# A change to a kernel

A Trainium2 kernel in raw Bass. Each change is traced through the code before it is run; then its result is given, and at the end why.

## The inputs

From the reference program:

~~~python
D_MODEL = 1024
BATCH = 1
SEQ = 512
DEPTH = 2
D_RNN = 1024
RNN_BLOCKS = 16
RNN_BLOCK = D_RNN // RNN_BLOCKS
CONV_WIDTH = 4
LRU_C = 8.0
N_HEADS = 16
QK_NOPE = 64
QK_ROPE = 32
V_HEAD = 64
Q_LORA = 384
KV_LORA = 256
ROPE_THETA = 10000.0
Q_BLOCK = 128
D_MIX = N_HEADS * V_HEAD
IN_WIDTH = 2 * D_RNN + Q_LORA + KV_LORA + QK_ROPE + 2 * D_MIX
D_FF = 3 * D_MODEL
FFN_CONV_WIDTH = 3
ALPHA = (2 * DEPTH) ** 0.25
BETA = (8 * DEPTH) ** -0.25
EPS = 1e-6
NEG_INF = -1e30
HY_WIDTH = D_MODEL // 4
HY_GROUPS = 4
ATT_WIDTH = D_MODEL // 2
ATT_HEADS = 4
ATT_HEAD_DIM = ATT_WIDTH // (2 * ATT_HEADS)
POOL_WINDOWS = (2, 4, 8, 16)
POOL_WIDTH = D_MODEL - HY_WIDTH - ATT_WIDTH
POOL_GROUP = POOL_WIDTH // len(POOL_WINDOWS)
IN_WIDTH_2 = 3 * HY_WIDTH + 3 * ATT_WIDTH + POOL_WIDTH
ROPE_THETA_2 = 500000.0
ROPE_DIM = ATT_HEAD_DIM // 4
HY_EMB = 33
HY_BANDS = (HY_EMB - 1) // 2
HY_FILTER_HIDDEN = 64
HY_DECAY_TARGET = 1e-2
HY_FAST_DECAY = 0.3
HY_SLOW_DECAY = 1.5
HY_SHIFT = 0.0
def setup_inputs(seed=0):
    out = dict(first_inputs(seed))
    for name, value in second_inputs(seed + 1).items():
        if name != "x":
            out[name + "_2"] = value
    return out
def setup_inputs(seed=0):
    import zlib
    import numpy as np
    out = dict(_drawn_inputs(seed))
    spreads = {}
    factors = {'gx_b': 8.0,
     'ga_b': 27.099,
     'q_norm_g': 8.0,
     'kv_norm_g': 8.0,
     'ffn_conv_b': 3.672,
     'hy_conv_b_2': 3.948,
     'hy_fb1_2': 6.194,
     'hy_freq1_2': 5.392,
     'hy_fb2_2': 4.656,
     'hy_freq2_2': 5.101,
     'att_lq1_2': 7.924,
     'att_lk1_2': 5.522,
     'att_lk2_2': 11.13,
     'att_subln_g_2': 3.466,
     'pool_b_2': 7.706,
     'pool_scale_2': 4.454,
     'moe_bgc_2': 7.952,
     'moe_bgf_2': 25.298,
     'ple_bg_2': 26.165,
     'att_lq2_2': 4.401}
    for name, (base, spread) in spreads.items():
        noise = np.random.default_rng([zlib.crc32(name.encode()), seed]).standard_normal(out[name].shape)
        drawn = base * np.exp(spread * noise) if base else spread * noise
        out[name] = jnp.asarray(drawn.astype(out[name].dtype))
    for name, factor in factors.items():
        out[name] = (out[name] * factor).astype(out[name].dtype)
    return out
~~~

## The kernel

This version passes the check below. Parts that the changes do not touch are left out, as marked.

~~~python
from contextlib import ExitStack
from itertools import product
import numpy as np
import concourse.bass as bass
from concourse import mybir
F32 = mybir.dt.float32
F32R = mybir.dt.float32r
I32 = mybir.dt.int32
ALU = mybir.AluOpType
ACT = mybir.ActivationFunctionType
AXX = mybir.AxisListType.X
ds = bass.ds
P = 128
S = 512
D = 1024
# ... lines 16 to 23 left out
FC = FF // P
# ... lines 25 to 60 left out
    at, out = 0, {}
# ... lines 62 to 71 left out
        self.sem, self.n, self.off = sem, 0, 0
# ... lines 73 to 93 left out
    def at(self, name, kb, shape, dt=F32):
        size = int(np.prod(shape[1:])) * 4
        off = self.base + int(kb * 1024)
        assert off + size <= self.end, (name, off + size - self.end)
        return self.nc.alloc_sbuf_tensor_at(name, shape, dt, offset=off)
class Shared:
    def __init__(self, nc, mem, ps):
        self.ps = ps
# ... lines 102 to 109 left out
        self.eps = mem.at("eps", 207.0625, [P, 4])
# ... lines 111 to 115 left out
def split_unit(g, nc, sem, sh, slot, split_slot, n, apart=None):
# ... lines 117 to 165 left out
def unit_products(pe, nc, sem, sh, xh, xl, bank, n, parity, first=True, last=True, ready=None, order=range(8), apart=None):
# ... lines 167 to 169 left out
        if ready is not None and k in ready:
            pe.wait_ge(sem[ready[k][0]], ready[k][1])
        mm = three(nc, bank, wh[:, k, :], wl[:, k, :], xh[:, k, :], xl[:, k, :],
                   first and k == order[0], last and k == order[-1])
    mm.then_inc(sem["unit_done"], 1)
def two_units(pe, nc, sem, sh, xh, xl, banks, n, parity, ready, order=tuple(range(C8)), at_first=1):
# ... lines 176 to 185 left out
    def at(name, value):
        return value + layer * per_layer[name]
    return at
def shifted_norm(nc, sem, sh, r, z0, x0, t0, ident, ones_c, ones_d, eps, eps_copy, gain, shift, sqb, sqa, za, tk, of_x):
    ps, z, xh, xl = sh.ps, sh.z, sh.xh, sh.xl
# ... lines 191 to 278 left out
    class Scalar:
        def residual(self, act, m):
            if m:
                act.wait_ge(sem["t_taken"], t0 + m)
            nc.scalar.activation(ps_res, xh[:, m, :], ACT.Copy, scale=ALPHA).then_inc(sem["t_ready"], 1)
        def root_there(self, act):
            nc.scalar.activation(eps_copy, eps, ACT.Sqrt).then_inc(sem["sqrt_there"], 1)
        def squares(self, act, m):
# ... lines 287 to 291 left out
            nc.scalar.activation(sqb[:, m % 2, :], z[:, m, :], ACT.Square).then_inc(sem["sq_part"], 1)
        def root(self, act):
            act.wait_ge(sem["var_ready"], r + 1)
            nc.scalar.activation(std, var, ACT.Sqrt, bias=eps).then_inc(sem["std_there"], 1)
        def normalise(self, act):
            for k in range(C8):
                act.wait_ge(sem["zn_ready"], r * C8 + k + 1)
                nc.scalar.activation(xh[:, k, :], z[:, k, :], ACT.Identity, scale=gain(k), bias=shift(k))
                nc.scalar.activation(z[:, k, :], z[:, k, :], ACT.Identity, scale=gain(k), bias=shift(k)).then_inc(sem["xa_ready"], 1)
# ... lines 301 to 314 left out
def entry_sums(nc, sem, sh, r, x0, ident, ones_d, bias, shift_b, eps, sqb, sqa, tk):
    ps, z = sh.ps, sh.z
    ps_bias, ps_sums, ps_sq, ps_sq7, ps_delta = ps[:, 7, 256:256 + C8], ps[:, 1, 0:4 * C8], ps[:, 3, 0:4], ps[:, 2, 0:4], ps[:, 4, :]
    delta, square, var, std, rstd, part = (tk[:, n, :] for n in range(6))
    class Tensor:
        def mean_bias(self, pe):
            nc.tensor.matmul(ps_bias, ones_d, bias, start=True, stop=True).then_inc(sem["bias_mm"], 1)
# ... lines 322 to 355 left out
    class Scalar:
        def rows(self, act, gain, zn):
            def square(k):
# ... lines 359 to 361 left out
                nc.scalar.activation(sqb[:, k % 2, :], z[:, k, :], ACT.Square).then_inc(sem["sq_part"], 1)
# ... lines 363 to 370 left out
            nc.scalar.activation(std, var, ACT.Sqrt, bias=eps).then_inc(sem["std_there"], 1)
# ... lines 372 to 381 left out
def entry_norm(nc, sem, sh, ident, par, g0, b0, tk):
    ps, z, xh, xl = sh.ps, sh.z, sh.xh, sh.xl
# ... lines 384 to 397 left out
    def scalar(act):
        for k in range(C8):
# ... lines 400 to 402 left out
            nc.scalar.activation(z[:, k, :], z[:, k, :], ACT.Identity, scale=g, bias=b).then_inc(sem["xa_ready"], 1)
# ... lines 404 to 419 left out
def first_block(nc, mem, sh, d_x, d_pos, d_cst, d_w, d_gw, d_par, d_par2):
    with ExitStack() as ctx:
        ps, xh, xl = sh.ps, sh.xh, sh.xl
        at = mem.at
# ... lines 424 to 453 left out
        cst, ones_d, eps, par2, tk, apart_next = sh.cst, sh.ones_d, sh.eps, sh.par2, sh.tk, sh.apart
# ... lines 455 to 474 left out
        sem, sem_range = sems(nc, ctx, names)
# ... lines 476 to 511 left out
        with nc.Block() as block:
# ... lines 513 to 551 left out
            def _(g):
                nc.gpsimd.memset(ones_d[:, :], 1.0 / D).then_inc(sem["consts"], 1)
                nc.gpsimd.memset(ones_c[:, :], 1.0 / P).then_inc(sem["consts"], 1)
                nc.gpsimd.memset(eps[:, 3:4], EPS1).then_inc(sem["consts"], 1)
                nc.gpsimd.memset(eps[:, 0:1], LN_EPS).then_inc(sem["consts"], 1)
                nc.gpsimd.memset(eps[:, 1:2], 1e-6).then_inc(sem["consts"], 1)
# ... lines 558 to 594 left out
            def _(pe):
                pe.sem_inc(sem["unit_done"], SPLIT)
                for layer in range(DEPTH):
# ... lines 598 to 700 left out
                    def weigh(p):
                        pe.wait_ge(sem["pt_ready"], at("pt_ready", 6 * p + 6))
                        for j in range(4):
                            for i in range(2):
                                h = 2 * p + i
                                mm = nc.tensor.matmul(ps[64 * i:64 * i + 64, 5, j * P:S], vals[:, j, h * VH:h * VH + VH],
                                                      pt[:, i, PT_KEYS[j]:PT_KEYS[j] + (4 - j) * P], start=(j == 0), stop=(j == 3),
                                                      skip_group_check=True)
# ... lines 709 to 808 left out
            def _(act):
                act.dma_start(sh.ring[:, 0, :], d_w[0:1].rearrange("a p n -> p (a n)")).then_inc(sem["first_in0"], 16)
                act.wait_ge(sem["first_in0"], 16)
                nc.scalar.activation(sh.wh[:, 0, :, :].rearrange("p a b -> p (a b)"), sh.ring[:, 0, :], ACT.Copy).then_inc(sem["first_hi0"], 1)
                for k in range(C8):
                    act.wait_ge(sem[f"x_in{k // 2}"], 16)
                    nc.scalar.activation(xh[:, k, :], sh.z[:, k, :], ACT.Copy).then_inc(sem["first_xh"], 1)
# ... lines 816 to 818 left out
                for layer in range(DEPTH):
                    at = counts(layer, PER1)
                    act.wait_ge(sem["abs_ready"], at("abs_ready", 1))
                    nc.scalar.activation(lru[:, 1, :], lru[:, 0, :], ACT.Exp, scale=-1.0).then_inc(sem["expl_ready"], 1)
                    for u in range(U_X):
                        act.wait_ge(sem["unit_done"], at("unit_done", SPLIT + u + 1))
                        nc.scalar.activation(lat[:, u, :], ps[:, u % 4, :], ACT.Copy).then_inc(sem["lat_evac"], 1)
# ... lines 826 to 830 left out
                    for n in range(4):
                        nc.scalar.activation(kt[64:96, n // 2, n % 2, :], tmp[64:96, 0, :], ACT.Copy).then_inc(sem["kpe_ready"], 1)
                    def rnn_gates(p):
# ... lines 834 to 854 left out
                        nc.scalar.activation(m2(p), av[:, p, :], ACT.Square).then_inc(sem["a_ready"], 1)
                    for m in range(C8):
                        act.wait_ge(sem["unit_done"], at("unit_done", SPLIT + U_X + m + 1))
                        nc.scalar.activation(rnn_in[:, m, :], ps[:, x_bank(m), :], ACT.Identity, scale=col(layer, "conv_w", 3 * C8 + m),
                                             bias=col(layer, "conv_b", m)).then_inc(sem["x_tap"], 1)
                        if m == 0:
                            for n, (bank, width) in enumerate(((4, KVC * P), (5, QC * P))):
                                act.wait_ge(sem["lat_mm"], at("lat_mm", n + 1))
                                nc.scalar.activation(stat[:, n, :], ps[:, bank, :], ACT.Sqrt, scale=float(D) / width,
                                                     bias=eps[:, 3:4]).then_inc(sem["lat_std"], 1)
# ... lines 865 to 878 left out
                    for p in range(PAIRS):
                        act.wait_ge(sem["m2_ready"], at("m2_ready", p + 1))
                        nc.scalar.activation(m2(p), m2(p), ACT.Sqrt).then_inc(sem["mu_ready"], 1)
# ... lines 882 to 885 left out
                    def evac_q(h, bank):
# ... lines 887 to 890 left out
                        nc.scalar.activation(qt[0:64, h % 2, :], ps[0:64, bank, :], ACT.Copy, scale=SCALE1).then_inc(sem["qn_ready"], 1)
                    def evac_k(p):
                        act.wait_ge(sem["k_mm"], at("k_mm", p + 1))
                        nc.scalar.activation(kt[0:64, p % 2, 0, :], ps[0:64, 7, :], ACT.Copy)
                        nc.scalar.activation(kt[0:64, p % 2, 1, :], ps[64:P, 7, :], ACT.Copy).then_inc(sem["k_ready"], 1)
# ... lines 896 to 919 left out
                    for p in range(PAIRS):
# ... lines 921 to 931 left out
                        nc.scalar.activation(tb[:, :], ps[:, 6, :], ACT.Tanh, scale=0.5).then_inc(sem["gb_sig"], 1)
                        evac_pt(h + 1)
                        act.wait_ge(sem["unit_done"], at("unit_done", SPLIT + gate_unit(p, 1) + 1))
                        nc.scalar.activation(tga[:, :], ps[:, 7, :], ACT.Tanh, scale=0.5).then_inc(sem["ga_sig"], 1)
# ... lines 936 to 945 left out
                    with act.Fori(0, FC // 4) as i:
                        for j in range(4):
                            f = i * 4 + j
                            act.wait_ge(sem["ff_done"], at("ff_done", HEAD + (f - 1 if j else f)))
                            for half in range(2):
                                act.wait_ge(sem["unit_done"], at("unit_done", SPLIT + f * 2 + (U_UP + half + 1)))
                                nc.scalar.activation(taps[:, j % 2, half, :], ps[:, 2 * j + half, :], ACT.Identity,
                                                     scale=col(layer, "ffw", f + (2 * 2 * FC + half * FC)),
                                                     bias=col(layer, "ffb", f + half * FC)).then_inc(sem["ff_tap"], 1)
# ... lines 955 to 967 left out
            def _(dve):
# ... lines 969 to 991 left out
                for layer in range(DEPTH):
# ... lines 993 to 1096 left out
                    def row_max(h):
                        c = h % 4 * 4
                        def top(b):
                            at_ = SCORE_AT[b]
                            V.reduce_max(small[:, 1, c + b:c + b + 1], ps[:, SCORE_BANK[b], at_:at_ + (b + 1) * P], AXX, negate=True
                                         ).then_inc(sem["nmax_ready"], 1)
                        for b in (3, 2):
                            dve.wait_ge(sem["s_mm"], at("s_mm", 4 * h + 4 - b))
                            own = ps[:, SCORE_BANK[b], b * P:b * P + P]
                            step.step(dve, V.tensor_tensor(own, own, mask, ALU.add))
                            top(b)
                        dve.wait_ge(sem["s_mm"], at("s_mm", 4 * h + 4))
                        for b in (0, 1):
                            at_ = SCORE_AT[b] + b * P
                            own = ps[:, SCORE_BANK[b], at_:at_ + P]
                            step.step(dve, V.tensor_tensor(own, own, mask, ALU.add))
                        top(0)
                        top(1)
# ... lines 1115 to 1201 left out
HW, AW, PW = D // 4, D // 2, D // 4
AHEADS = 4
HYC, AC, PC = HW // P, AW // P, PW // P
# ... lines 1205 to 1233 left out
PAR2, NPAR2 = columns([("hw", 9 * HYC), ("hb", 3 * HYC), ("fb1", 1), ("fr1", 1), ("fb2", 1), ("fr2", 1),
                       ("bias", HYC), ("lq1", 1), ("lq2", 1), ("lk1", 1), ("lk2", 1), ("lam0", 1), ("lam1", 1),
                       ("sub_g", 1), ("pool_b", PC), ("pool_s", PC), ("in_g", C8), ("in_b", C8), ("ln1_g", C8),
                       ("ln1_b", C8), ("ple_b", C8), ("rbias", 20), ("fw1", FH), ("fw2", FH), ("fw3", 2 * HW),
                       ("poolw", PC * P), ("router", C8 * 20)])
# ... lines 1239 to 1241 left out
TAB, NTAB = columns([("z", S), ("win", 4 * HW), ("trig", 2 * S), ("icnt", PC * S)])
PADW = 8
HALVES = list(range(8, 16)) + list(range(8)) + list(range(16, 32))
def turns_of(n, k, of):
    return len(range(k, n, of))
# ... lines 1247 to 1253 stand in the diff
        "o_mm2": 4 * AHEADS, "o_sc": 4 * AHEADS, "o_sq": 4 * AHEADS, "o_std": AHEADS, "o_nrm": AHEADS, "ot_mm": AHEADS,
        "att_done": AHEADS, "router_ready": 1, "logit_mm": 1, "logits": 1, "route_mm": 1, "r_max": 2, "r_exp": 2,
        "picks": 1, "rank_mm": 1, "slot_mm": 1, "slots": 1, "spare_ready": 1, "idx_ready": 1, "half_ready2": 1, "xrow_mm": 8,
# ... lines 1257 to 1264 left out
def second_block(nc, mem, sh, sems_before, d_cst, d_tab, d_w, first_unit, d_par, d_p, d_pw, d_rt, d_eu, d_ed, xrows, ypicks, out):
    with ExitStack() as ctx:
# ... lines 1267 to 1273 stand in the diff
        win = at_("win", 76, [P, 4, HW])
        hy = at_("hy", 80, [P, 3 * HYC, S])
        qk = at_("qk", 92, [P, 2 * AC, S])
# ... lines 1277 to 1281 left out
        icnt = at_("icnt", 132, [P, PC, S])
        emb = at_("emb", 136, [P, S])
        rhs3_h = at_("rhs3_h", 148, [P, 4, 3 * HW], F32R)
        rhs3_l = at_("rhs3_l", 160, [P, 4, 3 * HW], F32R)
        ys_h = at_("ys_h", 148, [P, 2 * NF, HW], F32R)
        folded = at_("folded", 156, [P, NF, HW])
        ys_l = at_("ys_l", 160, [P, 2 * NF, HW], F32R)
        yfull = [at_("yfull0", 188, [P, 2, 2, HW]), at_("yfull1", 168, [P, 2, 2, HW])]
        pool = at_("pool", 172, [P, PC, S + 2 * PADW])
        pacc = at_("pacc", 176.25, [P, PC, S + 2 * PADW])
        pw = at_("pw", 180.5, [P, 2, S + 2 * PADW])
        spec = at_("spec", 172, [P, 8, S])
# ... lines 1294 to 1308 left out
        apart, par, ones_d, eps, tk1 = sh.apart, sh.par2, sh.ones_d, sh.eps, sh.tk
# ... lines 1310 to 1314 left out
        earlier = at_("earlier", 154.75, [P, 5 * EXPERTS])
# ... lines 1316 to 1338 left out
        hid = at_("hid", 192, [P, 2, S])
        tmp = at_("tmp2", 196, [P, 2, S])
        cst = at_("cst2", 204.625, [P, NCST2])
        ones = at_("ones2", 205.75, [P, P])
        small = at_("small2", 206.75, [P, 2, 12])
        headv = at_("headv", 206.875, [P, 2, 16])
        lamt = at_("lamt", 207, [P, 8])
        half_b = at_("half_b2", 207.09375, [P, C8])
        ones_c = at_("ones_c2", 206.25, [P, P])
        sqb = at_("sqb2", 148, [P, 2, S])
        sqa = at_("sqa2", 152, [P, S])
# ... lines 1350 to 1356 stand in the diff
                 "router_ready", "logit_mm", "logits", "route_mm", "r_max", "r_exp", "picks", "rank_mm", "slot_mm", "slots", "spare_ready", "idx_ready", "half_ready2",
                 "rt_in", "xrow_mm", "xrow_evac", "xrow_out", "xg_in0", "xg_in1", "xgt_mm", "xgt_lo", "xgt_hi",
                 "ew_up0", "ew_up1", "ew_up2", "ew_dn0", "ew_dn1", "ew_dn2", "es_up0", "es_up1", "es_dn0", "es_dn1", "e_hi", "e_lo", "up_mm", "silu", "hact", "hactt_mm", "hactt",
                 "dn_half", "dn_mm", "y_lo", "y_hi", "y_out0", "y_out1", "yg_in0", "yg_in1", "yg_in2", "yg_in3", "zt_mm", "zt_taken",
                 "tk_mean", "tk_sq", "tk_std", "tk_norm", "xt_mm", "pg_sig", "pp_done", "pt_hi", "pt_lo", "pq_mm", "pq_evac", "stored", "in_rstd", "in_rows", "consts"])
        sem, sem_range = sems(nc, ctx, names)
# ... lines 1363 to 1376 left out
            first = t // 2 + 2 * P * (t % 2)
            return slice(first, first + 2 * P - 1, 2)
        def recips(n):
# ... lines 1380 to 1385 stand in the diff
        PLE_BANK, PLE_FILL = (3, 2, 7, 3), {0: (0,), 1: (1,), 2: range(2, 2 * PLE_EARLY)}
        LAST_FIRST = (6, 7, 0, 1, 2, 3, 4, 5)
        entry = entry_norm(nc, sem, sh, sh.cst[:, 0:P], par, PAR2["in_g"][0], PAR2["in_b"][0], tk1)
        norms = [shifted_norm(nc, sem, sh, layer, (1 + layer) * C8, (1 + 2 * layer) * C8, layer * C8, ident, ones_c[:, :], ones_d[:, :],
                              eps[:, 0:1], eps[:, 2:3], lambda k: col("ln1_g", k), lambda k: col("ln1_b", k),
                              sqb, sqa[:, :], za[:, :], tk1, False) for layer in range(DEPTH)]
        nc.all_engine_barrier(sems_to_clear=range(min(sem_range.start, sems_before.start), max(sem_range.stop, sems_before.stop)))
        with nc.Block() as block:
            @block.sync
            def _(sp):
                for layer in range(DEPTH):
# ... lines 1397 to 1402 left out
                    sp.dma_start(icnt[:, :, :], d_tab[:, a:a + w].rearrange("p (a n) -> p a n", a=PC)).then_inc(sem["tab_in"], 16)
# ... lines 1404 to 1416 left out
                    sp.wait_ge(sem["s_mm2"], at("s_mm2", 4 * AHEADS))
# ... lines 1418 to 1455 left out
            def _(g):
                step = Count(sem["pool_step"])
                g.sem_inc(sem["w_split"], SPLIT + 1)
                g.sem_inc(sem["w_hi"], 1)
                nc.gpsimd.memset(ones[:, :], 1.0).then_inc(sem["consts"], 1)
                nc.gpsimd.memset(ones_c[:, :], 1.0 / P).then_inc(sem["consts"], 1)
                for layer in range(DEPTH):
                    at = counts(layer, PER2)
                    nc.gpsimd.memset(pool[:, :, :], 0.0).then_inc(sem["pool_zero"], 1)
# ... lines 1465 to 1567 left out
            def _(pe):
                pe.sem_inc(sem["unit_done"], SPLIT)
                for layer in range(DEPTH):
                    at = counts(layer, PER2)
                    T = nc.tensor
# ... lines 1573 to 1585 left out
                    for n in range(2 * AC):
# ... lines 1587 to 1589 left out
                        if n == 0:
                            pe.wait_ge(sem["par_in2"], at("par_in2", 16))
                            pe.wait_ge(sem["tab_in"], at("tab_in", 32))
                            pe.wait_ge(sem["pool_in"], at("pool_in", PC))
# ... lines 1594 to 1598 left out
                            T.matmul(ps[:, 7, 0:2], ones[:, :], lamt[:, 0:2], start=True, stop=True).then_inc(sem["lam_mm"], 1)
# ... lines 1600 to 1604 left out
                        if n == 2 * AC - 2:
                            pe.wait_ge(sem["sine"], at("sine", 2))
                        if n >= 2 * AC - 2:
                            filters(n - (2 * AC - 2))
                    for q in range(AC):
# ... lines 1610 to 1613 left out
                        for kk, t in [(kk, t) for t in range(4) for kk in range(2)] if q == 0 else product(range(2), range(4)):
                            k, tok = 2 * q + kk, slice(t * P, t * P + P)
                            if q == 0 and kk == 0:
                                pe.wait_ge(sem["cos_done"], at("cos_done", 2 * AC - 3 + t))
                            mm = three(nc, ps[:, t, :], xh[:, k, tok], xl[:, k, tok], flat(sh.wh, n, kk), flat(sh.wl, n, kk),
                                       k == 0, k == 7, skip_group_check=True)
                        mm.then_inc(sem["unit_done"], 1)
# ... lines 1621 to 1628 stand in the diff
                            pe.wait_ge(sem["spec_evac"], at("spec_evac", 2 * NF - 5 + j))
                        unit(ps[:, 6 + j % 2, :], hy_unit(j), hy_unit(j) % 2)
                    def values_out():
                        pe.wait_ge(sem["hy_v"], at("hy_v", HYC))
                        for c in range(HYC):
                            for t in range(4):
                                mm = T.transpose(ps[:, 6 + c, t * P:t * P + P], hy[:, 4 + c, tokens(t)], ident)
                            mm.then_inc(sem["vt_mm"], 1)
                    def spectra(n):
                        q, part, parity = n // 4, n // 2 % 2, n % 2
                        u = V_DFT + q
                        if n == 0:
                            pe.wait_ge(sem["kf_done"], at("kf_done", 2))
                            pe.wait_ge(sem["vt_ready"], at("vt_ready", HYC))
# ... lines 1643 to 1652 left out
                    def inverse(q):
                        n = V_IDFT + q
                        if q == 0:
                            pe.wait_ge(sem["ys_ready"], at("ys_ready", NG))
                            pe.wait_ge(sem["hy_ready"], at("hy_ready", 3 * HYC))
# ... lines 1658 to 1666 left out
                    def scores(n):
# ... lines 1668 to 1670 left out
                        if b == 0:
                            pe.wait_ge(sem["st_lo"], at("st_lo", h + 1))
                        qh, ql, kh, kl = stacks[h]
                        for i, (q, k) in enumerate(((qh, kh), (ql, kh), (qh, kl))):
                            for c in range(2):
                                own = slice(64 * c, 64 * c + 64)
                                mm = T.matmul(ps[:, 2 * (n % 2) + c, :], q[own, b * P:b * P + P], k[own, :], start=i == 0, stop=i == 2,
                                              skip_group_check=True)
                        mm.then_inc(sem["s_mm2"], 1)
                    def turn(n):
# ... lines 1681 to 1683 left out
                        else:
                            pe.wait_ge(sem["pool_done"], at("pool_done", PC))
                        if n >= 7 and n % 4 == 3:
                            pe.wait_ge(sem["ot_taken"], at("ot_taken", (n - 3) // 4))
                        for j in range(4):
                            mm = T.transpose(ps[:, 4, j * P:j * P + P], pexp[:, n % 2, 0, j * P:j * P + P], ident)
                        mm.then_inc(sem["t_mm2"], 1)
                    def weigh(n):
                        h = n // 4
                        pe.wait_ge(sem["at_ready"], at("at_ready", n + 1))
                        if n:
                            pe.wait_ge(sem["o_sq"], at("o_sq", n))
                        for j in range(4):
                            mm = T.matmul(ps[:, 5, 0:P], att[:, n % 2, j * P:j * P + P], v4[:, j, h * P:h * P + P],
                                          start=(j == 0), stop=(j == 3))
                        mm.then_inc(sem["o_mm2"], 1)
                    def turn_out(h):
                        pe.wait_ge(sem["o_nrm"], at("o_nrm", h + 1))
                        pe.wait_ge(sem["at_ready"], at("at_ready", 4 * AHEADS if h == AHEADS - 1 else 4 * h + 7))
# ... lines 1703 to 1719 stand in the diff
                                 ).then_inc(sem["poolm_mm"], 1)
                    hyena_unit(1)
                    for n in range(4 * AHEADS):
                        turn(n)
                        if n + 2 < 4 * AHEADS:
# ... lines 1725 to 1730 stand in the diff
                            spectra(2 * (n - DFT_AT[0]))
                        if n in IDFT_AT:
                            inverse(IDFT_AT.index(n))
# ... lines 1734 to 1738 left out
                        if IDFT_AT.count(n) > 1:
                            inverse(IDFT_AT.index(n) + 1)
                    pe.wait_ge(sem["p_ready2"], at("p_ready2", 8 * AHEADS))
                    mix_order = [6, 7, 2, 3, 4, 0, 1, 5]
                    def out_pair(chunks, units=(0, 1)):
                        for m in units:
                            for k in chunks:
                                mm = three(nc, ps[:, m + 2, :], sh.wh[:, m, k, :], sh.wl[:, m, k, :], mix_h[:, k, :], mix_l[:, k, :],
                                           k == mix_order[0], k == mix_order[-1], skip_group_check=True)
                            if k == mix_order[-1]:
                                mm.then_inc(sem["unit_done"], 1)
                    pe.wait_ge(sem["att_done"], at("att_done", AHEADS - 1))
# ... lines 1751 to 1758 left out
                    pe.wait_ge(sem["att_done"], at("att_done", AHEADS))
# ... lines 1760 to 1901 left out
            def _(act):
                for layer in range(DEPTH):
                    at = counts(layer, PER2)
                    A = nc.scalar.activation
# ... lines 1906 to 1917 left out
                    def filter_sin(n):
                        act.wait_ge(sem["angle"], at("angle", n + 1))
                        A(hid[0:FH, n, :], hid[0:FH, n, :], ACT.Sin).then_inc(sem["sine"], 1)
                    act.wait_ge(sem["pool_zero"], at("pool_zero", 1))
                    for n in range(PC):
                        act.wait_ge(sem["unit_done"], at("unit_done", SPLIT + V_POOL + n + 1))
                        A(pool[:, n, PADW:PADW + S], ps[:, 6 + n, :], ACT.Copy).then_inc(sem["pool_in"], 1)
                    for n in range(2 * AC):
                        act.wait_ge(sem["unit_done"], at("unit_done", SPLIT + V_QK + n + 1))
                        A(qk[:, n, :], ps[:, n % 4, :], ACT.Copy, scale=0.125 if n < AC else 1.0).then_inc(sem["proj_evac2"], 1)
                        if n == 1:
                            act.wait_ge(sem["lam_mm"], at("lam_mm", 1))
                            A(lamt[:, 2:4], ps[:, 7, 0:2], ACT.Exp).then_inc(sem["lam_exp"], 1)
# ... lines 1931 to 1934 left out
                    def stack_high(h):
                        qh, _, kh, _ = stacks[h]
                        act.wait_ge(sem["qk_ready"], at("qk_ready", AC + h + 1))
                        if h == 2:
                            act.wait_ge(sem["st_lo"], at("st_lo", 2))
                        if h == 3:
                            act.wait_ge(sem["st_lo"], at("st_lo", 3))
                            act.wait_ge(sem["s_mm2"], at("s_mm2", 4))
                        A(qh[:, :], qk[:, h, :], ACT.Copy)
                        A(kh[:, :], qk[:, AC + h, :], ACT.Copy).then_inc(sem["st_hi"], 1)
                    stack_high(0)
                    stack_high(1)
                    stack_high(2)
# ... lines 1948 to 1955 stand in the diff
                    def values_high(c):
                        act.wait_ge(sem["vt_mm"], at("vt_mm", c + 1))
                        A(rhs3_h[:, :, HW + c * P:HW + c * P + P], ps[:, 6 + c, :].rearrange("p (t e) -> p t e", e=P), ACT.Copy
                          ).then_inc(sem["vt_hi"], 1)
                    def expo(n):
# ... lines 1961 to 1963 left out
                        for c in range(2):
                            A(pexp[:, n % 2, c, :], ps[:, 2 * (n % 2) + c, :], ACT.Exp,
                              bias=small[:, n % 2, 2 + c:3 + c], accum_out=small[:, n % 2, 4 + c:5 + c]
                              ).then_inc(sem["p_ready2"], 1)
                    def evac_at(n):
                        act.wait_ge(sem["t_mm2"], at("t_mm2", n + 1))
                        if n >= 2:
                            act.wait_ge(sem["o_mm2"], at("o_mm2", n - 1))
                        A(att[:, n % 2, :], ps[:, 4, :], ACT.Copy).then_inc(sem["at_ready"], 1)
                    def head_out(n):
                        h, b = n // 4, n % 4
                        act.wait_ge(sem["o_mm2"], at("o_mm2", n + 1))
                        if b == 0 and h >= 2:
# ... lines 1977 to 1994 stand in the diff
                    for n in range(4 * AHEADS):
                        evac_at(n)
                        if n + 2 < 4 * AHEADS:
# ... lines 1998 to 2000 left out
                        if n == VT_AT:
                            values_high(0)
                            values_high(1)
# ... lines 2004 to 2009 stand in the diff
                    norm.residual(act, 0)
                    norm.root_there(act)
                    for m in range(C8):
# ... lines 2013 to 2015 left out
                        if m == 2:
                            act.wait_ge(sem["p_in"], at("p_in", 32))
                            A(early_ph[:, :, :], early_p[:, :, :], ACT.Copy, scale=0.5).then_inc(sem["pt_hi"], 1)
                            A(early_wh[:, :, :], early_w[:, :, :], ACT.Copy).then_inc(sem["pt_hi"], 1)
                    def ple_evac(m):
                        act.wait_ge(sem["pq_mm"], at("pq_mm", m + 1))
                        A(spec[:, m, :], ps[:, PLE_BANK[m], :], ACT.Copy).then_inc(sem["pq_evac"], 1)
# ... lines 2023 to 2028 left out
                    A(pT_h[:, :, :], pT[:, :, :], ACT.Copy, scale=0.5).then_inc(sem["pt_hi"], 1)
                    A(late_wh[:, :, :], late_w[:, :, :], ACT.Copy).then_inc(sem["pt_hi"], 1)
                    act.wait_ge(sem["half_ready2"], at("half_ready2", 1))
                    def rows_evac(n):
                        act.wait_ge(sem["xrow_mm"], at("xrow_mm", n + 1))
                        t, half = n // 2, n % 2
                        A(xr[:, t, half * S:half * S + S], ps[:, 4 + half, :], ACT.Copy).then_inc(sem["xrow_evac"], 1)
# ... lines 2036 to 2038 left out
                    for m in range(C8):
# ... lines 2040 to 2043 left out
                        A(to, ps[:, m % 4, :], ACT.Tanh, scale=0.5, bias=half_b[:, m:m + 1]).then_inc(sem["pg_sig"], 1)
                        if m == 1:
                            act.wait_ge(sem["logit_mm"], at("logit_mm", 1))
                            A(logits[:, :], ps[:, 6, :], ACT.Copy).then_inc(sem["logits"], 1)
                            rows_evac(0)
                        if m == RANK_AT:
                            act.wait_ge(sem["r_max"], at("r_max", 1))
                            A(rtr[:, 1, :, 0:4], rtr[:, 1, :, 0:4], ACT.Exp).then_inc(sem["r_exp"], 1)
                            act.wait_ge(sem["r_max"], at("r_max", 2))
                            A(rtr[:, 6, :, 0:1], rtr[:, 6, :, 0:1], ACT.Exp).then_inc(sem["r_exp"], 1)
                        for n in ROWS_AT.get(m, ()):
                            rows_evac(n)
                    def weights_high(j, parts):
# ... lines 2057 to 2062 left out
                        for u in parts:
# ... lines 2064 to 2066 left out
                            A(ew_h[:, n % HI_SLOTS, :], ew[:, b, u * D:u * D + D], ACT.Copy).then_inc(sem["e_hi"], 1)
# ... lines 2068 to 2072 left out
                    def y_evac(j):
# ... lines 2074 to 2076 left out
                        A((y_b if j % 2 else y_a)[:, 0:S], ps[:, 5, :], ACT.Copy).then_inc(sem["y_lo"], 1)
                    weights_high(0, range(UP_PARTS))
                    turn_evac(0)
                    for j in range(TILES):
# ... lines 2081 to 2085 left out
                        A(sil[:, :], ps[:, 2 + j % 2, 0:DE], ACT.Silu).then_inc(sem["silu"], 1)
# ... lines 2087 to 2094 left out
                    for c in range(4):
# ... lines 2096 to 2099 left out
                        A(tk[:, 3, c:c + 1], tk[:, 2, c:c + 1], ACT.Sqrt, scale=1.0 / D, bias=eps[:, 0:1]).then_inc(sem["tk_std"], 1)
                    if layer + 1 < DEPTH:
                        act.wait_ge(sem["par_in2"], at("par_in2", 32))
                    for i, k in enumerate(LAST_FIRST):
# ... lines 2104 to 2110 left out
                        if layer + 1 < DEPTH or i % 2 == 0:
                            A(z[:, k, :], ps[:, k, :], ACT.Identity, scale=g_, bias=b_).then_inc(sem["xa_ready"], 1)
            @block.vector
            def _(dve):
                step = Count(sem["dve_step2"])
                dve.sem_inc(sem["z_ready"], C8)
                for layer in range(DEPTH):
# ... lines 2118 to 2131 left out
                    V.tensor_tensor(lamt[:, 0:2], col("lq1", 0, 2), col("lk1", 0, 2), ALU.mult).then_inc(sem["lam_prod"], 1)
# ... lines 2133 to 2149 left out
                    def pooling(n):
                        dve.wait_ge(sem["pool_in"], at("pool_in", n + 1))
# ... lines 2152 to 2162 left out
                        V.tensor_tensor(pacc[:, n, 0:S], pacc[:, n, 0:S], src[:, PADW:PADW + S], ALU.subtract
                                        ).then_inc(sem["pool_y"], 1)
                    dve.wait_ge(sem["tab_in"], at("tab_in", 32))
                    dve.wait_ge(sem["trig_in"], at("trig_in", 32))
                    def cosine(n):
                        dve.wait_ge(sem["proj_evac2"], at("proj_evac2", n + 1))
                        if n >= 2:
                            dve.wait_ge(sem["qk_ready"], at("qk_ready", n - 1))
                        V.scalar_tensor_tensor(stat[:, n % 2, :], ps[:, n % 4, :], 0.125 if n < AC else 1.0, trig[:, 0, :],
                                               ALU.mult, ALU.mult).then_inc(sem["cos_done"], 1)
                    def rotated(n):
# ... lines 2174 to 2177 left out
                        V.tensor_tensor(qk[:, n, :], stat[:, n % 2, :], turned, ALU.add).then_inc(sem["qk_ready"], 1)
# ... lines 2179 to 2198 left out
                    rotated(2 * AC - 1)
                    def stack_low(h):
                        qh, ql, kh, kl = stacks[h]
                        dve.wait_ge(sem["st_hi"], at("st_hi", h + 1))
                        if h == 3:
                            dve.wait_ge(sem["s_mm2"], at("s_mm2", 4))
                        V.tensor_tensor(ql[:, :], qk[:, h, :], qh[:, :], ALU.subtract)
                        V.tensor_tensor(kl[:, :], qk[:, AC + h, :], kh[:, :], ALU.subtract).then_inc(sem["st_lo"], 1)
                    for t in range(4):
                        window(t)
                        if t in (1, 2):
                            stack_low(t - 1)
                        if t == 1:
                            pooling(1)
# ... lines 2213 to 2223 stand in the diff
                        V.tensor_tensor(rhs3_l[:, :, cols], ps[:, 6 + c, :].rearrange("p (t e) -> p t e", e=P), rhs3_h[:, :, cols],
                                        ALU.subtract).then_inc(sem["vt_ready"], 1)
                    def pool_out(n):
                        dve.wait_ge(sem["poolm_mm"], at("poolm_mm", n + 1))
                        do(V.tensor_scalar(tmp[:, n, :], ps[:, 4 + n, :], col("pool_b", n), col("pool_s", n), ALU.add, ALU.mult))
                        split(tmp[:, n, :], mix_h[:, HYC + AC + n, :], mix_l[:, HYC + AC + n, :], "pool_done")
                    def row_max(n):
                        dve.wait_ge(sem["s_mm2"], at("s_mm2", n + 1))
                        V.reduce_max(small[:, n % 2, 2:4], ps[:, 2 * (n % 2):2 * (n % 2) + 2, :], AXX, negate=True
                                     ).then_inc(sem["nmax2"], 1)
                    def difference(n):
# ... lines 2235 to 2237 left out
                        do(V.tensor_scalar(sm[:, 8:9], r[:, 1:2], sm[:, 4:5], lamt[:, 4:5], ALU.mult, ALU.mult))
                        V.scalar_tensor_tensor(pexp[:, n % 2, 0, :], pexp[:, n % 2, 1, :], sm[:, 8:9], pexp[:, n % 2, 0, :],
                                               ALU.mult, ALU.add).then_inc(sem["a_ready2"], 1)
                    def spectra_out(m):
# ... lines 2242 to 2248 left out
                        V.tensor_tensor(spec[:, 2 * m, :], even, odd, ALU.add).then_inc(sem["spec_evac"], 1)
# ... lines 2250 to 2252 left out
                        V.tensor_tensor(spec[:, 2 * m + 1, :], even, odd, ALU.subtract).then_inc(sem["spec_evac"], 1)
                    def norm_out(h):
                        dve.wait_ge(sem["o_std"], at("o_std", h + 1))
                        do(V.reciprocal(headv[:, h % 2, 4:8], headv[:, h % 2, 4:8]))
                        V.tensor_tensor(osb[:, h % 2, :, :], osb[:, h % 2, :, :],
                                        headv[:, h % 2, 4:8].unsqueeze(2).to_broadcast([P, 4, P]), ALU.mult
                                        ).then_inc(sem["o_nrm"], 1)
                    def att_out(h):
                        dve.wait_ge(sem["ot_mm"], at("ot_mm", h + 1))
                        V.tensor_scalar(tmp[:, h % 2, :], ps[:, 4, :], lamt[:, 5:6], None, ALU.mult).then_inc(sem["ot_taken"], 1)
                        dve.wait_ge(sem["ot_taken"], at("ot_taken", h + 1))
                        split(tmp[:, h % 2, :], mix_h[:, HYC + h, :], mix_l[:, HYC + h, :], "att_done")
                    def hyena_out():
                        dve.wait_ge(sem["att_done"], at("att_done", AHEADS - 1))
                        dve.wait_ge(sem["unit_done"], at("unit_done", SPLIT + V_OUT))
                        for c in range(HYC):
                            do(V.tensor_scalar(tmp[:, c, :], hy[:, 4 + c, :], col("bias", c), None, ALU.mult))
                            natural = tmp[:, c, :].rearrange("p (t o) -> p t o", o=2)
                            do(V.scalar_tensor_tensor(natural, ps[:, 6 + c, :].rearrange("p (o t) -> p t o", o=2), lamt[:, 6 + c:7 + c], natural,
                                                      ALU.mult, ALU.add))
# ... lines 2273 to 2281 stand in the diff
                    difference(0)
                    hy_taps(1)
                    hy_product(0)
                    for n in range(4 * AHEADS):
                        if n + 1 < 4 * AHEADS:
                            difference(n + 1)
                        if n + 2 < 4 * AHEADS:
                            row_max(n + 2)
                        if n >= 4 and n % 4 == 0:
# ... lines 2291 to 2298 stand in the diff
                            values_low(0)
                            values_low(1)
                        if n == 5:
                            dve.wait_ge(sem["norm_std"], at("norm_std", 1))
                            do(V.reciprocal(lamt[:, 6:8], lamt[:, 6:8]))
# ... lines 2304 to 2309 left out
                    norm_out(AHEADS - 1)
                    att_out(AHEADS - 1)
# ... lines 2312 to 2508 left out
                    def row_sum(c):
                        dve.wait_ge(sem["zt_taken"], at("zt_taken", c + 1))
                        do(V.scalar_tensor_tensor(yg[:, 2 * c, :], yg[:, 2 * c + 1, :], 1.0, yg[:, 2 * c, :], ALU.mult, ALU.add,
                                                  accum_out=tk[:, 0, c:c + 1]))
# ... lines 2513 to 2535 left out
        ps = ctx.enter_context(nc.psum_tensor("ps", [P, 8, S], F32))
# ... lines 2537 to 2613 left out
    both = np.stack([np.cos(ang), np.sin(ang)]).reshape(2, 2, P, 2, NG, P)
# ... lines 2615 to 2719 left out
~~~

## The check

Each version is built for the chip and then run in the instruction-level simulator with its race detector on. The run must end, and the outputs must be finite and agree with the reference within bounds. A version can fail by a data race, a semaphore race, a deadlock, NaN or inf, wrong values, a read of memory that it has not written, or a refusal by the build. The simulator fills memory that was never written with NaN and refuses most reads of bytes that still belong to an earlier tile.

## Change 1, to the kernel above

~~~diff
--- before.py
+++ after.py
@@ -1247,7 +1247,7 @@
 PER2 = {"w_split": U2, "unit_done": U2, "z_ready": C8, "x_ready": 2 * C8, "xa_ready": 2 * C8, "par_in2": 16, "tab_in": 32,
         "trig_in": 32, "p_in": 64, "pq_mm": C8, "pq_evac": PLE_EARLY, "rt_in": 16, "proj_evac2": 2 * AC, "cos_done": 2 * AC, "ot_taken": AHEADS, "hy_tap": 3 * HYC, "hy_ready": 3 * HYC, "hy_v": HYC,
         "f_mm": 2, "angle": 2, "sine": 2, "filt_mm": 4, "kf_win": 4, "kf_done": 2, "sqk": 1,
-        "norm_mm": 1, "norm_raw": 1, "norm_std": 1, "qk_ready": 2 * AC, "st_hi": AHEADS, "st_lo": AHEADS, "v_ready2": 4, "pool_in": PC, "pool_zero": 1,
+        "norm_mm": 1, "norm_std": 1, "qk_ready": 2 * AC, "st_hi": AHEADS, "st_lo": AHEADS, "v_ready2": 4, "pool_in": PC, "pool_zero": 1,
         "pool_y": PC, "poolm_mm": PC, "pool_done": PC, "vt_mm": HYC, "vt_hi": HYC, "vt_ready": HYC, "dft_mm": 3 * NG, "even_out": NF,
         "spec_evac": 2 * NF, "ys_ready": NG, "hy_done": HYC, "lam_prod": 1, "lam_mm": 1, "lam_exp": 1, "s_mm2": 4 * AHEADS,
         "nmax2": 4 * AHEADS, "p_ready2": 8 * AHEADS, "a_ready2": 4 * AHEADS, "t_mm2": 4 * AHEADS, "at_ready": 4 * AHEADS,
@@ -1267,7 +1267,7 @@
         ps, z, xh, xl = sh.ps, sh.z, sh.xh, sh.xl
         at_ = mem.at
         pexp = at_("pexp", 64, [P, 2, 2, S])
-        filt = at_("filt", 64, [P, 4, 2, HW])
+        filt = at_("filt", 188, [P, 4, 2, HW])
         att = at_("at", 72, [P, 2, S])
         trig = at_("trig", 72, [P, 2, S])
         osb = at_("osb2", 76, [P, 2, 4, P])
@@ -1350,7 +1350,7 @@
         za = at_("za2", 154, [P, S])
         names = (STREAM_SEMS + LN_SEMS + SHIFT_SEMS + ["par_in2", "cst_in2", "tab_in", "trig_in", "p_in", "proj_evac2", "cos_done", "ot_taken", "hy_tap",
                  "hy_ready", "hy_v", "f_mm", "angle", "sine", "filt_mm", "kf_win", "kf_done",
-                 "sqk", "norm_mm", "norm_raw", "norm_std", "qk_ready", "st_hi", "st_lo", "v_ready2", "pool_in", "pool_zero", "pool_step", "pool_y",
+                 "sqk", "norm_mm", "norm_std", "qk_ready", "st_hi", "st_lo", "v_ready2", "pool_in", "pool_zero", "pool_step", "pool_y",
                  "poolm_mm", "pool_done", "vt_mm", "vt_hi", "vt_ready", "dft_mm", "even_out", "spec_evac", "ys_ready",
                  "hy_done", "lam_prod", "lam_mm", "lam_exp", "s_mm2", "nmax2", "p_ready2", "a_ready2",
                  "t_mm2", "at_ready", "o_mm2", "o_sc", "o_sq", "o_std", "o_nrm", "ot_mm", "att_done", "dve_step2",
@@ -1380,6 +1380,7 @@
             at_ = 8 + n % 4 * 2
             return headv[:, n // 4 % 2, at_:at_ + 2]
         HY_AT = {0: 2, 1: 3, 7: 4, 8: 5}
+        NORM_AT = (2, 3)
         DFT_AT, VT_AT, IDFT_AT = (3, 4, 5, 6), 2, (12, 13)
         ROWS_AT, RANK_AT, LIST_AT = {2: (1, 2), 3: (3, 4), 4: (5, 6), 5: (7,)}, 3, 6
         NEXT_AT = (10, 12)
@@ -1621,8 +1622,6 @@
                     def hyena_unit(j):
                         if j == 0:
                             pe.wait_ge(sem["kf_win"], at("kf_win", 4))
-                        if j == 1:
-                            pe.wait_ge(sem["norm_raw"], at("norm_raw", 1))
                         if j in (2, 3):
                             pe.wait_ge(sem["hy_ready"], at("hy_ready", j - 1))
                         if j >= HY_EARLY:
@@ -1703,17 +1702,19 @@
                         for b in range(4):
                             mm = T.transpose(ps[:, 4, b * P:b * P + P], osb[:, h % 2, b, :], ident)
                         mm.then_inc(sem["ot_mm"], 1)
+                    def filter_norm(c):
+                        if c == 0:
+                            pe.wait_ge(sem["sqk"], at("sqk", 1))
+                        for t in range(4):
+                            for w in range(2):
+                                mm = T.matmul(ps[:, 5, P + c:P + c + 1], filt[:, t, w, c * P:c * P + P], ones[:, 0:1],
+                                              start=(t + w == 0), stop=(t == 3 and w == 1), skip_group_check=True)
+                        if c == HYC - 1:
+                            mm.then_inc(sem["norm_mm"], 1)
                     hyena_unit(0)
                     pe.wait_ge(sem["v_ready2"], at("v_ready2", 4))
                     scores(0)
                     scores(1)
-                    pe.wait_ge(sem["sqk"], at("sqk", 1))
-                    for c in range(HYC):
-                        for t in range(4):
-                            for w in range(2):
-                                mm = T.matmul(ps[:, 7, c:c + 1], filt[:, t, w, c * P:c * P + P], ones[:, 0:1],
-                                              start=(t + w == 0), stop=(t == 3 and w == 1), skip_group_check=True)
-                    mm.then_inc(sem["norm_mm"], 1)
                     for n in range(PC):
                         pe.wait_ge(sem["pool_y"], at("pool_y", n + 1))
                         T.matmul(ps[:, 4 + n, :], col("poolw", n * P, P), pacc[:, n, 0:S], start=True, stop=True
@@ -1725,6 +1726,8 @@
                             scores(n + 2)
                         if n in HY_AT:
                             hyena_unit(HY_AT[n])
+                        if n in NORM_AT:
+                            filter_norm(NORM_AT.index(n))
                         if n == VT_AT:
                             values_out()
                         if n in DFT_AT:
@@ -1948,8 +1951,6 @@
                     act.wait_ge(sem["unit_done"], at("unit_done", SPLIT + V_V + AC))
                     for t in range(4):
                         A(v4[:, t, :], ps[:, t, :], ACT.Copy).then_inc(sem["v_ready2"], 1)
-                    act.wait_ge(sem["kf_done"], at("kf_done", 2))
-                    A(filt[:, :, :, :], filt[:, :, :, :], ACT.Square).then_inc(sem["sqk"], 1)
                     def even_out(m):
                         act.wait_ge(sem["dft_mm"], at("dft_mm", m // 2 * 3 + m % 2 * 2 + 1))
                         A(spec[:, 2 * m + 1, :], ps[:, 6, :], ACT.Copy).then_inc(sem["even_out"], 1)
@@ -1977,18 +1978,17 @@
                             act.wait_ge(sem["ot_mm"], at("ot_mm", h - 1))
                         r = recips(n)[:, 0:1]
                         A(osb[:, h % 2, b, :], ps[:, 5, 0:P], ACT.Copy, scale=r).then_inc(sem["o_sc"], 1)
-                        A(hid[:, 0, 0:P], ps[:, 5, 0:P], ACT.Square, scale=r, accum_out=headv[:, h % 2, b:b + 1]
+                        unread = hid[:, 0, 0:P] if n > NORM_AT[-1] else spec[:, 7, S - P:S]
+                        A(unread, ps[:, 5, 0:P], ACT.Square, scale=r, accum_out=headv[:, h % 2, b:b + 1]
                           ).then_inc(sem["o_sq"], 1)
                         if b == 3:
                             act.wait_ge(sem["o_sq"], at("o_sq", n + 1))
                             A(headv[:, h % 2, 4:8], headv[:, h % 2, 0:4], ACT.Sqrt, scale=1.0 / P, bias=eps[:, 0:1]
                               ).then_inc(sem["o_std"], 1)
                         if n == 3:
-                            act.wait_ge(sem["norm_raw"], at("norm_raw", 1))
-                            A(lamt[:, 6:8], lamt[:, 6:8], ACT.Sqrt, bias=eps[:, 1:2]).then_inc(sem["norm_std"], 1)
+                            act.wait_ge(sem["norm_mm"], at("norm_mm", 1))
+                            A(lamt[:, 6:8], ps[:, 5, P:P + 2], ACT.Sqrt, bias=eps[:, 1:2]).then_inc(sem["norm_std"], 1)
                     hy_tile(0)
-                    act.wait_ge(sem["norm_mm"], at("norm_mm", 1))
-                    A(lamt[:, 6:8], ps[:, 7, 0:2], ACT.Copy).then_inc(sem["norm_raw"], 1)
                     expo(0)
                     expo(1)
                     hy_tile(1)
@@ -2004,6 +2004,9 @@
                         if n in DFT_AT:
                             even_out(n - DFT_AT[0])
                         head_out(n)
+                        if n == 1:
+                            act.wait_ge(sem["kf_done"], at("kf_done", 2))
+                            A(filt[:, :, :, :], filt[:, :, :, :], ACT.Square).then_inc(sem["sqk"], 1)
                         if n == 2:
                             stack_high(3)
                     norm = norms[layer][2]
@@ -2213,11 +2216,12 @@
                     dve.wait_ge(sem["kf_win"], at("kf_win", 4))
                     do(V.memset(filt[0:1, 0, 1, :], 0.0))
                     v = tmp[:, :, :].rearrange("p a (b c) -> p (a b) c", c=HW)
-                    for w, op in ((0, ALU.add), (2, ALU.subtract)):
+                    def filter_columns(w, op):
                         cols = slice(w * HW, w * HW + HW)
                         do(V.tensor_tensor(v, filt[:, :, 0, :], filt[:, :, 1, :], op))
                         split(v, rhs3_h[:, :, cols], rhs3_l[:, :, cols], "kf_done")
                         dve.wait_ge(sem["kf_done"], at("kf_done", w // 2 + 1))
+                    filter_columns(0, ALU.add)
                     def values_low(c):
                         dve.wait_ge(sem["vt_hi"], at("vt_hi", c + 1))
                         cols = slice(HW + c * P, HW + c * P + P)
@@ -2273,9 +2277,8 @@
                             do(V.tensor_tensor(tmp[:, c, :], tmp[:, c, :], hy[:, c, :], ALU.mult))
                             split(tmp[:, c, :], mix_h[:, c, :], mix_l[:, c, :], "hy_done")
                         dve.wait_ge(sem["hy_done"], at("hy_done", HYC))
-                    stack_low(2)
+                    row_max(0)
                     hy_taps(0)
-                    row_max(0)
                     row_max(1)
                     for n in range(PC):
                         pool_out(n)
@@ -2291,8 +2294,11 @@
                             norm_out((n - 4) // 4)
                         if n in HY_AT:
                             hy_taps(HY_AT[n])
+                        if n == 0:
+                            filter_columns(2, ALU.subtract)
                         if n == 1:
                             hy_product(1)
+                            stack_low(2)
                         if n == 3:
                             stack_low(3)
                         if n == VT_AT:
~~~

### Trace

1. Hunks in order.
   - PER2 and `names`: both drop `norm_raw`.
   - `filt` [P,4,2,256] (8 KiB) moves from KiB 64 to KiB 188.
   - `NORM_AT = (2, 3)` is new.
   - `hyena_unit(1)` loses its `norm_raw` wait.
   - PE: the norm matmuls move from before the head loop (bank 7, columns 0–1) into `filter_norm(c)` at loop trips 2 and 3 (bank 5, columns 128–129).
   - ACT: the Square of `filt` moves to the end of trip 1. The unread Square output of `head_out` goes to `spec[:,7,384:512]` for n ≤ 3. The Sqrt reads PSUM directly, and the `norm_raw` copy goes.
   - DVE: `filter_columns(2)` moves to trip 0 and `stack_low(2)` to trip 1. `row_max(0)` comes before `hy_taps(0)`.

2. Space of `filt`: 188..196 KiB. It covers `yfull0` (188..192) and `hid` (192..196), and `tmp` starts at 196. Could `window(2)` or `window(3)` write `hid` while PE still reads it? `filt[:,2]` covers `hid[:,0]` and `filt[:,3]` covers `hid[:,1]`. The filter matmuls start only after `sine` reaches 2, so `hid[:,0]` has no reader left. The wait inside `window` is left out; a wait on `filt_mm` 4 for the last tile would protect `hid[:,1]`. Nothing printed contradicts that, so no fault is claimed.

3. `yfull0` against `filt`: its writer is left out, but it follows the spectra of this layer. `spectra(0)` is issued on PE at n = 3, after `filter_norm(1)` in the same trip. TensorE matmuls complete in program order, so anything waiting on a spectra matmul also follows the last read of `filt`. DVE's read in `filter_columns(2)` precedes `kf_done` 2, which `spectra(0)` awaits. This overlap is ordered.

4. The unread output: `spec` starts at 172, so `spec[:,7,384:512]` is 187.5..188 KiB. The printed neighbours `pool`, `pacc` and `pw` end at 184.625, and `filt` begins at 188. The next writer of slot 7 is `even_out(3)` at n = 6, on ACT too. For n ≥ 4 the output is `hid[:,0,0:P]`, inside `filt[:,2]`. ACT has passed `act.wait_ge(sem["norm_mm"], at("norm_mm", 1))` at n = 3 by then, so `filt` is no longer read.

5. Semaphore chain, looking for a cycle. DVE trip 0 raises `kf_done` to 2. ACT trip 1 awaits it after `head_out(1)`, squares and raises `sqk`. PE trip 2 awaits `sqk` in `filter_norm(0)`. DVE trip 0 needs `row_max(2)`, hence `scores(2)` from PE trip 0, and `hy_taps(2)`, from `hyena_unit(2)` in PE trip 0. `head_out(1)` needs `weigh(1)`. The call of `weigh` is in the left-out tail of the PE loop; `weigh(n)` in trip n is the reading that fits, and it leaves no cycle. `st_lo` 3, now raised at DVE trip 1, is awaited by ACT at trip 2 and by `scores(8)` at PE trip 6, both later. `norm_raw` has no printed wait or increment left.

6. Removed waits. `hyena_unit(1)` writes bank 7, which the norms no longer use. The old Square and norm copy stood before `expo(0)` because `filt` shared bytes with `pexp`; with `filt` at 188 that need is gone.

7. Accumulation in bank 5. `start=True` clears the written bits of the whole bank, not its data. `weigh(n)` issues its four matmuls contiguously and `filter_norm(c)` its eight, so no open group is interrupted. Column 128, finished at trip 2, keeps its value when `weigh(2)`, `filter_norm(1)` and `weigh(3)` clear bits; the Trainium skill's PSUM page states that unwritten bytes keep their data and stay readable. The Sqrt's PSUM source is legal for ScalarE.

8. Bank 5 ownership at `filter_norm(0)`, PE trip 2. `weigh(1)` is done and ACT's `head_out(1)` reads `ps[:, 5, 0:P]` twice. Can the norm matmuls overlap those reads? PE waits on `sqk` 1, raised by the ACT Square issued after `head_out(1)`. ScalarE is strict FIFO and engine-attached increments fire on completion, so the reads are over.

9. Bank 5 at `filter_norm(1)`, PE trip 3. `if c == 0:` guards its only wait, so c = 1 waits on nothing. Before it, `weigh(2)` wrote bank 5 and raised `o_mm2` to 3. ACT trip 2 is `evac_at(2)`, a left-out part for `expo(4)`, `values_high(0)`, `values_high(1)`, then `head_out(2)`: wait `o_mm2` 3, a Copy and a Square, both reading `ps[:, 5, 0:P]`, with `o_sq` becoming 3. Does anything on PE wait for `o_sq` 3 before the eight matmuls into column 129?

10. PE between `weigh(2)` and `filter_norm(1)` has `turn(3)` and `scores(5)`; HY_AT has no key 3.
    - `turn(3)` needs `pexp` from `difference(3)`, whose input `expo(3)` ran in ACT trip 1. Its reuse of bank 4 needs `evac_at(2)`, which precedes `head_out(2)` on ACT. The printed wait on `ot_taken` starts at n = 7.
    - `scores(5)` rewrites banks 2–3, freed by `expo(3)`.
    - A few wait lines of both are left out, but neither touches a resource that `head_out(2)` frees.
    - The printed wait for that reader is `pe.wait_ge(sem["o_sq"], at("o_sq", n))` inside `weigh`. For `o_sq` 3 that is `weigh(3)`, after `filter_norm(1)`.

11. So PE may issue the norm matmuls for column 129 while ACT still has two `expo` activations, two `values_high` copies and the two bank 5 reads to do. Disjoint columns (0–127 against 129) do not help. The PSUM page says a TensorE write and a ScalarE read of one bank and quadrant collide whichever columns they use, and that PSUM must be guarded by bank. Both accesses span all 128 partitions, so every quadrant is shared.

12. Remaining bank 5 access: the Sqrt of `ps[:, 5, P:P + 2]` is issued after `o_sq` 4, so `weigh(4)`'s `o_sq` wait alone would not cover it. `weigh(4)` also awaits `at_ready` 5, raised by `evac_at(4)`, after the Sqrt on ACT. That one is ordered.

13. DVE's `tmp`: `pool_out` precedes `filter_columns(2)` on the same engine, with the waits of `do` in `difference(0)` between them, and `filter_columns` itself awaits `kf_done` 2 before going on. No cross-engine reader of `tmp` is printed here.

14. Weighing. Step 9 is the one found fault: `filter_norm(1)` writes bank 5 unordered against `head_out(2)`'s reads. No deadlock, stale read or accumulation fault was established. The forecast is a PSUM bank conflict, reported as a data race; what could overturn it is a wait in the few left-out lines of `turn`, `scores` or the loop tail.

Verdict before the run: it fails with a data race (chance of passing: 14 in 100).

### Result

The version failed with a data race.

~~~text
PsumBankConflict: PSUM bank conflict (core 0): Activation READ(ps) and the earlier PE WRITE(ps) both use PSUM bank 5, partitions 0-31, and nothing orders them: the earlier instruction is PE instruction #7463 and engine Activation is only synchronized with PE instructions through #7448.
Prior Instruction I-14053 :  PE Matmult out=[dt.float32@ps_set+2689:[[4096, 128], [1, 1]]] in=[dt.float32@ones2_11917_set:[[128, 128], [1, 1]], dt.float32@filt_11830_set+1152:[[2048, 128], [1, 128]]] start_tensor_calc=False stop_tensor_calc=False tile_size=(128, 128) tile_position=(0, 0) 
Current Instruction I-19270 : ACT Activation wait:S[o_mm2]>=3 out=[dt.float32@osb2_11833_set+256:[[1024, 128], [1, 128]]] in=[dt.float32@ps_set+2560:[[4096, 128], [1, 128]], 0, dt.float32@headv_11919_set+12:[[32, 128], [1, 1]], 0] func=ActivationFunctionType.Copy  update:S[o_sc]++1
~~~

## Trying a fix

Step 9 found it, and steps 10 and 11 hold: offset 2689 is bank 5, column 129, so PE #7463 belongs to `filter_norm(1)`. The `o_mm2`>=3 Copy is `head_out(2)`, synchronized only through #7448. A repair can wait for that trip's `o_sq` before the norm matmuls.

~~~diff
--- before.py
+++ after.py
@@ -1704,4 +1704,5 @@
                         mm.then_inc(sem["ot_mm"], 1)
                     def filter_norm(c):
+                        pe.wait_ge(sem["o_sq"], at("o_sq", NORM_AT[c]))
                         if c == 0:
                             pe.wait_ge(sem["sqk"], at("sqk", 1))
~~~

`NORM_AT[1]` is 3, and `o_sq` reaches 3 when the Square of `head_out(2)` completes, after its Copy, so both bank 5 reads precede column 129. For c = 0 the count 2 is already implied by `sqk`. `head_out(2)` needs only PE work from trip 2 or earlier, so no cycle appears. The remaining risk is a fault hidden behind this one, such as the new place of `filt` against left-out tiles. Chance of passing: 84 in 100.

The patched version passed the check.

The run confirms that awaiting `o_sq` 3 orders `head_out(2)`'s two reads before the column 129 matmuls, in the simulator only, not on a chip. That cures the fault. It gives up the colliding overlap, and likely the overlap of `spectra(0)` with those reads. The count 2 for c = 0 adds no order. The forecast's no-cycle argument places `weigh(2)` in trip 2, whose call is left out. The wait is one repair, not the only one: a bank that no other engine uses at that time would also keep the two accesses apart.

## Why change 1 failed

The deciding rule is the Trainium skill's PSUM page: accesses of two engines must be guarded by bank and quadrant, so disjoint columns give no protection. A chip would be harmed when the two overlap, because a TensorE write and a ScalarE read collide there. Before the change the norm matmuls used bank 7 ahead of the head loop, and `hyena_unit(1)` waited on `norm_raw` before writing that bank again.

The trace in hindsight. Steps 9 to 11 decided the case, and they hold. Step 8's closing of c = 0 agrees with the repair. Step 10 rested on left-out wait lines of `turn` and `scores`; the message settles that none of them orders the pair. Step 5 guessed that `weigh(n)` runs in trip n, and the gap of 15 PE instructions fits that: four transposes of `turn(3)`, six matmuls of `scores(5)` and five norm matmuls. Step 2 left the wait inside `window` open; the patched version keeps the same place for `filt`, and its run showed no fault there. The trace named no second fault, and none appeared.

To carry over. When matmuls move into a PSUM bank and quadrant that another engine already accesses, check on every trip that each of that engine's reads and writes there is ordered against them, since the existing wait may stand later on the same queue and disjoint columns give no protection.
